# A change to a kernel

A Trainium2 kernel in raw Bass. Each change is traced through the code before it is run; then its result is given, and at the end why.

## The inputs

From the reference program:

~~~python
D_MODEL = 1024
BATCH = 1
SEQ = 256
DEPTH = 2
CHUNK = 64
N_EVEN = (DEPTH + 1) // 2
N_ODD = DEPTH // 2
EPS = 1e-6
NEG_INF = -1e30
HEAD_DIM = 64
A_HEADS = 8
A_KV_HEADS = 2
A_GROUP = A_HEADS // A_KV_HEADS
A_WINDOW = 128
A_WIN_CHUNKS = A_WINDOW // CHUNK
B_HEADS = 8
B_LEFT_CHUNKS = 8
B_MAX_REL = 256
A_Q_W = A_HEADS * HEAD_DIM
A_KV_W = A_KV_HEADS * HEAD_DIM
B_W = B_HEADS * HEAD_DIM
IN_W = A_Q_W + 2 * A_KV_W + 3 * B_W
IN_SPLITS = [A_Q_W, A_Q_W + A_KV_W, A_Q_W + 2 * A_KV_W, A_Q_W + 2 * A_KV_W + B_W, A_Q_W + 2 * A_KV_W + 2 * B_W]
MIX_W = A_Q_W + B_W
C_HEADS = 16
C_Q_LORA = 384
C_KV_LORA = 256
C_NOPE = 64
C_ROPE = 32
C_QK = C_NOPE + C_ROPE
C_V = 64
ROPE_THETA = 10000.0
Q_BLOCK = 128
D_FF = 2816
N_EXPERTS = 8
TOP_K = 2
EXPERT_FF = 3584
kernel_name = "hybrid_chunk_causal_swa_u2_mla_moe"
~~~

The reference program's inputs, by name, type and shape:

~~~text
x: float32 [1, 256, 1024]
ev_attn_norm: float32 [1, 1024]
ev_w_in: float32 [1, 1024, 2304]
ev_a_q_norm: float32 [1, 64]
ev_a_k_norm: float32 [1, 64]
ev_a_sinks: float32 [1, 8]
ev_b_q_norm: float32 [1, 64]
ev_b_k_norm: float32 [1, 64]
ev_b_rel_bias: float32 [1, 8, 513]
ev_w_out: float32 [1, 1024, 1024]
ev_ffn_norm: float32 [1, 1024]
ev_w_gate: float32 [1, 1024, 2816]
ev_w_up: float32 [1, 1024, 2816]
ev_w_down: float32 [1, 2816, 1024]
od_attn_norm: float32 [1, 1024]
od_w_dq: float32 [1, 1024, 384]
od_q_a_norm: float32 [1, 384]
od_w_uq: float32 [1, 384, 1536]
od_w_dkv: float32 [1, 1024, 288]
od_kv_a_norm: float32 [1, 256]
od_w_ukv: float32 [1, 256, 2048]
od_q_norm: float32 [1, 96]
od_k_norm: float32 [1, 96]
od_w_o: float32 [1, 1024, 1024]
od_ffn_norm: float32 [1, 1024]
od_router: float32 [1, 1024, 8]
od_e_gate: float32 [1, 8, 1024, 3584]
od_e_up: float32 [1, 8, 1024, 3584]
od_e_down: float32 [1, 8, 3584, 1024]
~~~

## The kernel

This version passes the check below. Parts that the changes do not touch are left out, as marked.

~~~python
from contextlib import ExitStack
import numpy as np
import concourse.bass as bass
from concourse import mybir
ALU = mybir.AluOpType
ACT = mybir.ActivationFunctionType
AX = mybir.AxisListType
F32 = mybir.dt.float32
F32R = mybir.dt.float32r
I32 = mybir.dt.int32
U32 = mybir.dt.uint32
P = 128
D = 1024
KD = D // P
SEQ = 256
TB = SEQ // P
# ... lines 17 to 20 left out
HD = 64
# ... lines 22 to 28 left out
N_EXP = 8
E_FF = 3584
CAP = 128
CAP_N = 64
# ... lines 33 to 36 left out
NW = 512
# ... lines 38 to 49 left out
E_PIECE = RING * PIECE // E_RING
E_KIND = 8
# ... lines 52 to 59 left out
ROW_BANKS = (1, 3)
# ... lines 61 to 86 left out
C_ID, C_TRI, C_IOTA, C_DIST, C_MASK, C_ROT = 0, 128, 256, 384, 768, 1152
# ... lines 88 to 95 left out
G_ALL = G_CK + 1
# ... lines 97 to 113 left out
    for b, at, keys in ((0, 0, P), (1, P, 2 * P)):
# ... lines 115 to 131 left out
    def add(stage, src, nk, n, place, kind="", c=0):
# ... lines 133 to 148 left out
        for kind, name in (("gate", "w_gate"), ("up", "w_up")):
# ... lines 150 to 158 left out
    for j, (stage, src, nk, n) in enumerate(small):
# ... lines 160 to 163 left out
        at = [first + i for i, (c, _) in enumerate(O_ORDER) if c == j]
# ... lines 165 to 193 left out
    return sum(len(ended_banks(kind, m)) for m in range(n + 1))
# ... lines 195 to 198 left out
def trunk(nc, a, out):
# ... lines 200 to 212 left out
    with ExitStack() as ctx:
        def sb(name, shape, dt=F32):
            return ctx.enter_context(nc.sbuf_tensor(name, shape, dt))
        def sem(name):
            return ctx.enter_context(nc.semaphore(name))
        ring = sb("ring", [P, RING, PIECE])
        beside = sb("beside", [P, E_PIECE])
# ... lines 220 to 226 left out
        hT_hi = sb("hT_hi", [P, KD, SEQ], F32R)
        hT_lo = sb("hT_lo", [P, KD, SEQ], F32R)
        aT_hi = sb("aT_hi", [P, 5, SEQ], F32R)
        aT_lo = sb("aT_lo", [P, 5, SEQ], F32R)
        gs = flat[:, TB * D:TB * D + TB * NW].rearrange("p (t n) -> p t n", t=TB)
        act_t = sb("act_t", [P, TB, NW])
        y = flat[:, TB * D + TB * NW:]
        cst = sb("cst", [P, C_ALL])
        ones = sb("ones", [P, P])
        g_cols = sb("g_cols", [P, G_ALL])
# ... lines 237 to 250 left out
        ident = cst[:, C_ID:C_ID + P]
# ... lines 252 to 258 left out
        gsf = flat[:, TB * D:TB * D + TB * NW]
# ... lines 260 to 288 left out
        bank = [ctx.enter_context(nc.psum_tensor(f"bank{i}", [P, NW], F32)) for i in range(8)]
# ... lines 290 to 312 left out
        h_ready = sem("h_ready")
        first_gained = sem("first_gained")
# ... lines 315 to 387 left out
        def o_place(dst, g):
            m = g % HEADS0
            r = 64 * (m % 2)
            return dst[r:r + 64, m // 2, :]
# ... lines 392 to 406 left out
        def in_copy(i, t):
            n = lin[i]["n"]
            dst, src = dest["in"](t, i, n), bank[4 + 2 * (i % 2) + t][:, 0:n]
            if i == 0:
                dst = dst.rearrange("p (g two d) -> p two g d", two=2, d=HD)
                src = src.rearrange("p (two g d) -> p two g d", two=2, d=HD)
            return dst, src
# ... lines 414 to 425 left out
        def turns_after(p, q):
            if q != p["q0"] + 1:
                return None
            return 0 if p["kind"] == "gate" and p["c"] == 1 else \
                LAST_CHUNK if p["kind"] == "down" and p["c"] == LAST_CHUNK - 1 else None
# ... lines 431 to 447 left out
        idx_next, idx_cur, zero_u = (idx_t[:, i:i + 1] for i in range(3))
# ... lines 449 to 451 left out
        gate_cur, rinv_cur, seen_rows, seen_y = (gates[:, i:i + 1] for i in range(2, 6))
        oh = act_t
        e_hi_at = [w_hi[:, p, :].rearrange("p (a n) -> p a n", a=8) for p in range(SPLITS)]
        e_hi_at += [hT_hi[:, :, CAP:2 * CAP]]
        e_lo_at = [w_lo[:, p, :].rearrange("p (a n) -> p a n", a=8) for p in range(SPLITS)]
# ... lines 457 to 464 stand in the diff
        n_rowsT = flat[:, E_FF:E_FF + NW].rearrange("p (a n) -> p a n", a=4)
        ring_flat = ring[:, :, :].rearrange("p a b -> p (a b)")
        besides = [beside[:, :]] + [w_plain[:, m, 0:E_PIECE] for m in range(2)]
# ... lines 468 to 475 stand in the diff
        xT_halves = [part.rearrange("p (k s) -> p k s", k=KD // 2) for part in (gsf, y)]
        logits_done = sem("logits_done")
        router_ready = sem("router_ready")
# ... lines 479 to 486 left out
        cur_ready = sem("cur_ready")
# ... lines 488 to 498 left out
        n_silu = sem("n_silu")
        n_block = sem("n_block")
        n_hidden = sem("n_hidden")
# ... lines 502 to 514 stand in the diff
        FACTOR = {"in": (NORM, rinv_ready, 1), "dq": (NORM, rinv_ready, 3), "dkv": (NORM, rinv_ready, 3),
                  "uq": (2, lat_rinv, 1), "ukv": (64, lat_rinv, 2)}
        HEAD_SUMS0 = 5
        SPLIT_FIRST = {1: "ffn", 2: "dq"}
# ... lines 519 to 536 left out
        def per_step(s, even, more, unit=1):
            return upto(s, 2 * unit, unit * (more + (1 if even else 2)))
        def after_next(s):
            return s[0], s[1] + 1
        def narrow_arrived(s, even, i):
# ... lines 542 to 554 left out
        def _(sp):
            def load_rows(which):
                if which == "bias":
                    for dst, keys in ((bias0, P), (bias1, 2 * P)):
                        src = bass.AP(a["ev_b_rel_bias"].tensor, MAX_REL + 1 - P,
                                      [[1, P], [2 * MAX_REL + 1, B_HEADS], [1, keys]])
                        sp.dma_start(dst, src).then_inc(braw_loaded, 16)
# ... lines 562 to 573 left out
            for n, p in enumerate(pieces):
# ... lines 575 to 593 left out
                dst = ring[:, p["place"], 0:p["nk"] * p["n"]].rearrange("p (k n) -> p k n", k=p["nk"])
                sp.dma_start(dst, p["src"]).then_inc(arrived[p["place"]], 16)
            def load(e, i, dst, signal, cols=slice(0, E_PIECE)):
                kind, j = ("gate", "up", "down")[i // E_KIND], i % E_KIND
                if kind == "down":
                    src = a["od_e_down"][0, bass.ds(e, 1), :, :].rearrange("o (h p r) n -> p (o h) (r n)", h=2, p=P)
                    src = src[:, j // 4, j % 4 * E_PIECE + cols.start:j % 4 * E_PIECE + cols.stop]
                else:
                    src = a["od_e_" + kind][0, bass.ds(e, 1), j * P:(j + 1) * P, :].rearrange("o p n -> p (o n)")
                sp.dma_start(dst[:, cols], src).then_inc(signal, 16)
# ... lines 604 to 637 left out
            def load_tail(e):
                i, ends = E_PIECES - 1, (0, E_PIECE - 2 * D, E_PIECE - D, E_PIECE)
                for m, signal in enumerate((e_arrived[i % E_RING], *tail_arrived)):
                    load(e, i, e_ring(i), signal, slice(ends[m], ends[m + 1]))
            def load_narrow(s, final=False):
                at = slice(LAST_SLOT, LAST_SLOT + 1) if final else bass.ds(upto(s, 2, 1), 1)
# ... lines 644 to 653 left out
            def load_wide(s):
                e = sp.value_load(ids[0:1, bass.ds(upto(s, 2, 2), 1)], min_val=0, max_val=N_EXP - 1)
# ... lines 656 to 682 left out
        def experts_pe(pe, three, turn_norm):
# ... lines 684 to 687 left out
            def turn_late(t):
                pe.wait_ge(hT_hi_ready, 3 * KD + 2)
                pe.wait_ge(x_added, X_ADDS[3] - TB + t + 1)
                for k in range(KD // 2, KD):
                    at = (k - KD // 2) % (4 if t == 0 else 2) * P
                    b = 2 if t == 0 else (3, 0)[(k - KD // 2) // 2]
                    mm = pe.transpose(bank[b][:, at:at + P], xres[:, t, k * P:(k + 1) * P], ident)
                mm.then_inc(hT_turned, 1)
            def logits(t, ks):
                for k in ks:
                    at = (KD + k) * N_EXP
                    half, kk = divmod(k, KD // 2)
                    mm = pe.matmul(bank[4][:, t * P:(t + 1) * P], xT(half, kk, slice(t * P, (t + 1) * P)),
                                   cst[:, C_DIST + at:C_DIST + at + P], start=(k == 0), stop=(k == KD - 1))
                return mm
            first_half, last_half = range(KD // 2), range(KD // 2, KD)
# ... lines 704 to 707 left out
            pe.wait_ge(hT_hi_ready, 3 * KD + 3)
            logits(0, last_half)
            logits(1, first_half)
            pe.wait_ge(hT_hi_ready, 3 * KD + 4)
            pe.wait_ge(hT_lo_ready, 3 * KD + 1)
# ... lines 713 to 723 left out
            def first_rows():
                pe.wait_ge(first_gained, 1)
                pe.wait_ge(h_ready, 1)
                pe.wait_ge(first_hot, 1)
                for k in range(KD):
                    for t in range(TB):
                        mm = pe.matmul(bank[N_FIRST_BANKS[k // 4]][:, (k % 4) * CAP_N:(k % 4 + 1) * CAP_N],
                                       h[:, t, k * P:(k + 1) * P], oh[:, t, 0:CAP_N], start=(t == 0), stop=(t == 1))
                    if k % 4 == 3:
                        mm.then_inc(rows_turned, 1)
            def place(b=7):
# ... lines 735 to 748 stand in the diff
                return bank[b][:, :].rearrange("p (a n) -> p a n", a=4)
            def quarter(s, n):
                pe.wait_ge(lo_ready, upto(s, EQ, NQ + n + 1))
                for m, u in enumerate(units_at(n)):
                    wh, wl = (at[place_of(n)][:, 4 * m:4 * m + 4, :] for at in (e_hi_at, e_lo_at))
                    kind, k, b = unit_of(u)
                    if kind == "down":
                        half = slice(k % 8 * P, (k % 8 + 1) * P)
                        mm = three(out(D_BANK[b]), eT_hi[:, half], eT_lo[:, half], wh, wl, k == 0, k == 2 * HALF_K - 1)
                    else:
                        mm = three(out((G_BANK if kind == "gate" else U_BANK)[b]), hT_hi[:, k, 0:CAP], hT_lo[:, k, 0:CAP],
                                   wh, wl, k == 0, b in ended_banks(kind, n))
                mm.then_inc(quarter_used, 1)
            def wide(s):
                def turn(g):
                    pe.wait_ge(e_hidden, upto(s, E_UNITS, 4 if g < 3 else E_UNITS))
                    for b in range(4):
                        half, r = divmod(4 * g + b, HALF_K)
                        at = half * HALF_K * P
                        mm = pe.transpose(bank[T_BANK[g % 2]][:, b * P:(b + 1) * P],
                                          ye_act[:, at + r:at + HALF_K * P:HALF_K], ident)
# ... lines 770 to 772 left out
                for n in range(EQ):
                    if n in (0, 2):
                        pe.wait_ge(e_lo, upto(s, 2, n // 2 + 1))
                    if n == 3:
                        pe.wait_ge(gate_taken, per_step(s, False, 1))
                    if n == up0:
                        pe.wait_ge(idx_ready, per_step(s, False, 2))
# ... lines 780 to 786 left out
                    quarter(s, n)
                    if n >= down0 and (n - down0) % 4 == 1 and n + 4 < EQ:
                        turn((n - down0) // 4 + 1)
                    if n == 21:
# ... lines 791 to 798 stand in the diff
                def turn(g):
                    pe.wait_ge(n_hidden, upto(nth, 4, 2 if g == 0 else 4))
                    first, tiles = N_TURNS[g]
                    for b in range(tiles):
                        half, r = divmod(first + b, HALF_K // 2)
                        at = half * HALF_K * P // 2
                        mm = pe.transpose(bank[N_T_BANK[g % 2]][:, b * P:(b + 1) * P],
                                          n_act[:, at + r:at + HALF_K * P // 2:HALF_K // 2], ident)
                    mm.then_inc(n_turned, 1)
                def both(dst, n, left, rights, first, final):
                    for g in range(2):
                        mm = pe.matmul(dst[g * CAP_N:(g + 1) * CAP_N, 0:n], left, rights[g], start=first, stop=final)
                    return mm
                def here(i):
                    if is_beside(s, i):
                        pe.wait_ge(beside_arrived[i - E_RING], 16)
                    else:
                        pe.wait_ge(e_arrived[i % E_RING], narrow_arrived(s, even, i))
# ... lines 817 to 820 left out
                for i in range(2 * E_KIND):
# ... lines 822 to 825 left out
                    if i == E_KIND and opening(s):
                        pe.wait_ge(idx_ready, 1)
                    elif i == E_KIND:
                        pe.wait_ge(y_ready, per_step(s, even, 0))
                        pe.wait_ge(idx_ready, per_step(s, even, 1 if after == "nothing" else 2))
                    held = besides[i - E_RING] if is_beside(s, i) else e_ring(i)
                    w = held.rearrange("p (m g) -> p g m", g=2)
                    left = n_rowsT[:, k % 4, k // 4 * CAP_N:(k // 4 + 1) * CAP_N]
                    for b, (at, n) in enumerate(N_BLOCKS):
                        mm = both(bank[4 * up + b], n, left, [w[:, g, at:at + n] for g in range(2)], k == 0, k == KD - 1)
                        if k == KD - 1 and b < 3:
# ... lines 837 to 845 left out
                    if i == 5 and after == "wide":
                        pe.wait_ge(slot_ready, per_step(s, True, 2))
# ... lines 848 to 850 left out
                for k in range(2 * HALF_K):
# ... lines 852 to 854 left out
                    if after == "nothing" and k >= 2 * HALF_K - 2:
# ... lines 856 to 858 left out
                    left = n_actT[:, k // 2 * P + k % 2 * CAP_N:k // 2 * P + (k % 2 + 1) * CAP_N]
                    at = k * D
                    mm = both(bank[N_D_BANK], NW, left, [ring_flat[:, at + g * NW:at + (g + 1) * NW] for g in range(2)],
                              k == 0, k == 2 * HALF_K - 1)
                    if any((E_UNITS * (j + 1) - 1) // 2 == k for j in range(E_KIND)):
                        mm.then_inc(n_used, 1)
# ... lines 865 to 875 stand in the diff
                narrow((None, pair))
                wide((None, pair))
            pe.wait_ge(route_ready, 1)
            over = pe.value_load(ids[0:1, OVER_AT:OVER_AT + 1], min_val=0, max_val=OVER)
            with pe.Fori(0, over + (WIDES - 1 - PLAIN)) as u:
                narrow((u, PLAIN))
                wide((u, PLAIN))
            narrow((over + (WIDES - 1), 0))
            wide((over + (WIDES - 1), 0))
            narrow((over + WIDES, 0), "nothing")
        @block.tensor
        def _(pe):
            normed = {stage_pieces(s)[0]: n for n, s in enumerate(("in", "ffn", "dq"))}
            def three(dst, hi, lo, whi, wlo, first, final):
                pe.matmul(dst, hi, whi, start=first, stop=False)
                pe.matmul(dst, lo, whi, start=False, stop=False)
                return pe.matmul(dst, hi, wlo, start=False, stop=final)
            def product(q, dst, s_hi, s_lo, ks=None):
# ... lines 894 to 896 left out
                if n in normed:
                    pe.wait_ge(hT_lo_ready, KD * normed[n] + k0 + kn)
                for k in ks or range(k0, k0 + kn):
                    for o in range(0, p["n"], NW):
                        for t in range(TB):
                            m = min(NW, p["n"] - o)
                            at = (k - k0) * p["n"] + o
                            mm = three(dst(t, o // NW)[:, 0:m], s_hi(k, t), s_lo(k, t),
# ... lines 905 to 911 left out
            def flags(p, k):
                if p["kind"] == "rows":
                    return k == 0 and p["c"] == 0, k == p["nk"] - 1 and p["c"] == 1
                if p["kind"] != "down":
                    return k == 0, k == p["nk"] - 1
                lastc = max(x["c"] for x in pieces if x["kind"] == "down")
# ... lines 918 to 922 left out
            def turn_norm(n, banks=range(4)):
                for b in banks:
# ... lines 925 to 928 left out
                    for kk in range(2):
                        for t in range(TB):
                            k = 2 * b + kk
                            at = kk * SEQ + t * P
                            mm = pe.transpose(norm_bank(n, b)[:, at:at + P], xres[:, t, k * P:(k + 1) * P], ident)
                    mm.then_inc(hT_turned, 1)
            def turn_latents(ks, src, of):
                pe.wait_ge(copied_act, of["na"])
                pe.wait_ge(copied_dve, of["nd"])
                for k in ks:
                    for t in range(TB):
                        mm = pe.transpose(lat_at(k)[:, t * P:(t + 1) * P],
                                          src[:, t, (k - ks[0]) * P:(k - ks[0] + 1) * P], ident)
# ... lines 942 to 950 left out
            def o_last_quarter():
# ... lines 952 to 957 left out
                for t in range(TB):
                    for k in (k0, k0 + 1):
                        at = (k - k0) * NW
                        rows = slice(t * P, (t + 1) * P)
                        mm = three(o_bank(j, t)[:, :], hT_hi[:, k, rows], hT_lo[:, k, rows],
# ... lines 963 to 996 left out
            def heads0():
                def turn(u, dst):
                    for t in range(TB):
                        mm = pe.transpose(dst[:, t * P:(t + 1) * P], q_pair(u, t), ident)
                    if turns_k(u):
                        for t in range(TB):
                            mm = pe.transpose(dst[:, SEQ + t * P:SEQ + (t + 1) * P], k_pair(u, t), ident)
# ... lines 1004 to 1009 left out
                for i in range(STEPS0):
# ... lines 1011 to 1038 left out
                    if 0 <= n < HEADS0:
# ... lines 1040 to 1043 left out
                        for m in range(3):
                            mm = pe.transpose(bank[0][:, m * P:(m + 1) * P], pn[:, n % 2, m * P:(m + 1) * P], ident)
# ... lines 1046 to 1059 left out
            def attention(g0, g1):
                for i in range(g0, g1 + 5):
                    if i < g1:
# ... lines 1063 to 1065 left out
                        for j, src in enumerate((qs(0), qs(1), ks(0), ks(1))):
                            mm = pe.transpose(bank[i % 2][0:w, j * P:(j + 1) * P], src, ident)
# ... lines 1068 to 1085 left out
                    if g0 <= j < g1:
# ... lines 1087 to 1089 left out
                        for m in range(3):
                            mm = pe.transpose(bank[6][:, m * P:(m + 1) * P],
                                              pn[:, j % 2, m * P:(m + 1) * P], ident)
# ... lines 1093 to 1107 left out
            def ffn():
                chunks = max(pieces[n]["c"] for n in stage_pieces("ffn")) + 1
                width = [min(NW, D_FF - c * NW) for c in range(chunks)]
                def turn(c):
                    pe.wait_ge(hidden_ready, c + 1)
                    for b in range(width[c] // P):
                        for t in range(TB):
                            at = (b % 2) * SEQ + t * P
                            mm = pe.transpose(bank[2 * (c % 2) + b // 2][:, at:at + P],
                                              act_t[:, t, b * P:(b + 1) * P], ident)
                    mm.then_inc(hidden_turned, 1)
                for n in stage_pieces("ffn"):
                    p = pieces[n]
                    c = p["c"]
                    if p["kind"] == "gate" and c >= 2:
                        pe.wait_ge(hidden_ready, c)
                    if p["kind"] == "up" and c >= 1:
                        pe.wait_ge(aT_lo_ready, c)
                    if p["kind"] == "down":
# ... lines 1127 to 1129 left out
                    base = {"gate": gate_bank(c), "up": 2 - 2 * (c % 2), "down": 4}[p["kind"]]
                    for q in range(p["q0"], p["q1"]):
                        if p["kind"] == "down":
# ... lines 1133 to 1138 left out
                    if p["kind"] == "down" and c < chunks - 2:
# ... lines 1140 to 1147 left out
            pe.transpose(bank[7][:, 0:G_ALL], g_rows, ident[0:G_ALL, 0:G_ALL]).then_inc(gains_turned, 1)
# ... lines 1149 to 1175 left out
        def experts_act(act, link):
# ... lines 1177 to 1189 left out
            act.wait_ge(first_gained, 1)
            link(half_squares(0, 0))
            act.activation(ss[:, 2:2 + TB], ss[:, 0:TB], ACT.Identity, bias=eps[:, 0:1], scale=1.0 / D)
            act.wait_ge(hT_turned, 4 * 3 + 3)
            act.activation(xT(1, slice(0, KD // 2), slice(0, P)), bank[2][:, :].rearrange("p (a n) -> p a n", a=4),
# ... lines 1195 to 1198 left out
            link(half_squares(1, NORM))
            for t in range(TB):
                o = act.activation(rt[:, NORM + t:NORM + t + 1], ss[:, NORM + t:NORM + t + 1], ACT.Sqrt,
# ... lines 1202 to 1210 stand in the diff
                o = act.activation(route[:, 13, t:t + 1], route[:, 12, t:t + 1], ACT.Exp,
                                   scale=rinv[:, NORM + t:NORM + t + 1])
            o.then_inc(e_once, 1)
            def take_gathered(first, banks):
                for m in range(2):
                    act.wait_ge(rows_turned, first + m)
                    act.activation(hT_hi[:, 4 * m:4 * m + 4, 0:CAP],
                                   bank[banks[m]][:, :].rearrange("p (a n) -> p a n", a=4), ACT.Copy)\
                       .then_inc(e_hi, 1)
            act.activation(rt[:, 1:2], eps[:, 0:1], ACT.Silu)
            for m in range(2):
                act.wait_ge(rows_turned, m + 1)
                act.activation(n_rowsT[:, :, m * CAP_N:(m + 1) * CAP_N],
                               bank[N_FIRST_BANKS[m]][:, 0:4 * CAP_N].rearrange("p (a n) -> p a n", a=4), ACT.Copy)\
                   .then_inc(first_rows_half if m == 0 else n_rows, 1)
            act.wait_ge(idx_ready, 1)
            act.activation(cur_pair, next_pair, ACT.Copy).then_inc(gate_taken, 1)
            def take_half_rows(turned, src):
                act.wait_ge(rows_turned, turned)
# ... lines 1230 to 1236 left out
            def next_pair_taken(s, narrow):
                act.wait_ge(y_ready, per_step(s, narrow, 1))
                act.wait_ge(idx_ready, per_step(s, narrow, 2))
                act.activation(cur_pair, next_pair, ACT.Copy).then_inc(gate_taken, 1)
            def wide(s):
# ... lines 1242 to 1246 left out
                for n in range(EQ):
# ... lines 1248 to 1260 left out
                    if n == 73:
                        take_half_rows(per_step(s, False, 2, 2), bank[0])
                act.wait_ge(quarter_used, upto(s, EQ, NQ + EQ))
                act.wait_ge(gate_taken, per_step(s, False, 1))
                act.wait_ge(idx_taken, per_step(s, False, 1))
                for half in range(2):
                    o = act.activation(ye[:, half * NW:(half + 1) * NW], bank[D_BANK[half]][:, :], ACT.Copy,
# ... lines 1268 to 1270 left out
            def narrow(s, after="wide"):
                even = not opening(s)
                nth = after_next(s)
                act.wait_ge(gate_taken, per_step(s, even, 1))
# ... lines 1275 to 1286 left out
                if after == "wide":
                    take_gathered(per_step(s, True, 2, 2) - 1, ROW_BANKS)
                    for n in range(2):
                        split(s, n)
                elif after == "narrow":
                    take_half_rows(per_step(s, even, 2, 2), bank[ROW_BANKS[0]])
                act.wait_ge(n_used, upto(nth, E_PIECES, E_PIECES))
                act.wait_ge(gate_taken, per_step(s, even, 1))
                act.wait_ge(idx_taken, per_step(s, even, 1))
                act.activation(ye[:, 0:NW], bank[N_D_BANK][:, :], ACT.Copy, scale=gate_cur).then_inc(y_ready, 1)
                if after != "nothing":
                    next_pair_taken(s, even)
                if after == "wide":
                    for n in range(2, AHEAD):
                        split(s, n)
            narrow(FIRST, "narrow")
            for pair in range(PLAIN):
                narrow((None, pair))
                wide((None, pair))
            act.wait_ge(route_ready, 1)
            over = act.value_load(ids[0:1, OVER_AT:OVER_AT + 1], min_val=0, max_val=OVER)
            with act.Fori(0, over + (WIDES - 1 - PLAIN)) as u:
                narrow((u, PLAIN))
                wide((u, PLAIN))
            narrow((over + (WIDES - 1), 0))
            wide((over + (WIDES - 1), 0))
            narrow((over + WIDES, 0), "nothing")
        @block.scalar
        def _(act):
# ... lines 1316 to 1321 left out
            def split_to(q1):
                while split[0] < min(q1, NQ):
# ... lines 1324 to 1328 left out
                    elif n == 1 and q - p["q0"] < 3:
                        act.wait_ge(second_arrived[q - p["q0"]], 16)
                    elif n == 1:
                        act.wait_ge(arrived[p["place"]], 16)
                    elif k0 == 0:
# ... lines 1334 to 1341 left out
            def square_sums(n):
# ... lines 1343 to 1351 left out
                act.activation(rt[:, NORM:NORM + TB], ss[:, NORM:NORM + TB], ACT.Sqrt, bias=eps[:, 0:1],
                               scale=1.0 / D).then_inc(norm_sqrt, 1)
            def norm(n):
# ... lines 1355 to 1359 left out
                for k in range(KD):
# ... lines 1361 to 1368 left out
                    act.activation(hT_hi[:, k, :], bank[k // 2][:, (k % 2) * SEQ:(k % 2 + 1) * SEQ], ACT.Copy,
                                   scale=g_cols[:, G_FWD[n] + k:G_FWD[n] + k + 1]).then_inc(hT_hi_ready, 1)
# ... lines 1371 to 1390 left out
            def in_evict(i):
                act.wait_ge(quarter_used, pieces[i]["q1"])
                act.wait_ge(rinv_ready, 1)
                dst, src = in_copy(i, 0)
                act.activation(dst, src, ACT.Copy, scale=rinv[:, NORM:NORM + 1]).then_inc(copied_act, 1)
# ... lines 1396 to 1414 left out
            def heads0():
                act.wait_ge(rows_loaded, 48)
                for i in range(STEPS0):
                    for u in (0, 1) if i == 0 else ():
                        act.wait_ge(qk_turned, 2 * u + 2)
                        src = bank[2 * u]
                        o = act.activation(qT0[:, u, :], src[:, 0:SEQ], ACT.Copy, scale=g_cols[:, G_AQ:G_AQ + 1])
                        if turns_k(u):
                            o = act.activation(kT_of(u), src[:, SEQ:2 * SEQ], ACT.Copy,
                                               scale=g_cols[:, G_AK:G_AK + 1])
# ... lines 1425 to 1442 left out
                    if i in TURN_STEP:
# ... lines 1444 to 1448 left out
                        else:
                            act.activation(qT0[:, u % 2, :], bank[0][:, 0:SEQ], ACT.Copy,
                                           scale=g_cols[:, G_BQ:G_BQ + 1])
                            act.activation(kT_of(u), bank[0][:, SEQ:2 * SEQ], ACT.Copy,
                                           scale=g_cols[:, G_BK:G_BK + 1]).then_inc(qkT_ready, 2)
# ... lines 1454 to 1636 left out
        def rope(eng, v, turned, table, link):
            half = C_ROPE // 2
            n = v.shape[1]
# ... lines 1640 to 1649 left out
        def experts_dve(dve, projection, split_to, link):
            R = lambda i: route[:, i, :].rearrange("p (t e) -> p t e", e=N_EXP)
            def between(j):
                if j == 0:
# ... lines 1654 to 1656 left out
                    dve.tensor_tensor(by_k(router_gained), by_k(router),
                                      g_cols[:, G_FWD[3]:G_FWD[3] + KD].unsqueeze(2).to_broadcast([P, KD, N_EXP]),
# ... lines 1659 to 1662 left out
                    o.then_inc(first_gained, 1)
# ... lines 1664 to 1667 left out
            dve.tensor_reduce(lower, ident[:, CAP_N:], AX.X, ALU.add)
            below = cst[:, C_IOTA:C_IOTA + N_EXP].unsqueeze(1).to_broadcast([P, TB, N_EXP])
            link(dve.tensor_scalar(R(14), below, -float(N_EXP), None, ALU.add))
            wide = lambda v: v.unsqueeze(2).to_broadcast([P, TB, N_EXP])
            raw = bank[4][:, 0:TB * P].rearrange("p (t c) -> p t c", t=TB)[:, :, 0:N_EXP]
            dve.wait_ge(logits_done, 1)
            for n, (src, hot, top) in enumerate(((raw, 2, 10), (R(3), 4, 11))):
# ... lines 1675 to 1682 left out
                link(dve.tensor_tensor(R(hot), R(14), wide(first), ALU.is_equal))
# ... lines 1684 to 1692 left out
            iota = cst[:, C_IOTA:C_IOTA + CAP]
            dve.wait_ge(first_gained, 1)
            dve.wait_ge(h_ready, 1)
            dve.wait_ge(norm_sqrt, 4)
            for t in range(TB):
                o = dve.tensor_scalar(oh[:, t, 0:CAP].rearrange("p (b n) -> p b n", b=2),
                                      iota[:, 0:CAP_N].unsqueeze(1).to_broadcast([P, 2, CAP_N]),
# ... lines 1700 to 1711 left out
            def take_placed(b=7):
                dve.tensor_scalar(idx_next, bank[b][:, 0:1], NOBODY, None, ALU.add)
                dve.tensor_copy(next_pair, bank[b][:, 1:3]).then_inc(idx_ready, 1)
            def take_halves_placed(b=7):
                dve.tensor_scalar(idx_next, bank[b][:, 0:1], 2.0, lower, ALU.mult, ALU.add)
                dve.tensor_copy(next_pair, bank[b][:, 1:3]).then_inc(idx_ready, 1)
            def take_gathered(first, banks):
                for m in range(2):
                    dve.wait_ge(e_hi, first + m)
                    dve.tensor_tensor(hT_lo[:, 4 * m:4 * m + 4, 0:CAP],
                                      bank[banks[m]][:, :].rearrange("p (a n) -> p a n", a=4),
                                      hT_hi[:, 4 * m:4 * m + 4, 0:CAP].bitcast(F32), ALU.subtract).then_inc(e_lo, 1)
# ... lines 1724 to 1729 left out
            link(dve.tensor_scalar(narrow_by, rank, WIDES - 0.5, float(CAP - CAP_N), ALU.is_gt, ALU.mult))
            link(dve.tensor_tensor(cnt[:, 7, :], cnt[:, 0, :], narrow_by, ALU.add))
            link(dve.tensor_scalar(cnt[:, 1, :], cnt[:, 7, :], float(CAP) + 0.5, None, ALU.is_gt))
# ... lines 1733 to 1739 left out
            def next_cur(s, narrow, last=False):
                at = bass.ds(LAST_SLOT if last else upto(s, 2, 2 if narrow else 3), 1)
                dve.tensor_copy(pick_t[:, :, 1:2], gate_t[:, :, at])
                dve.tensor_copy(cur[:, :].unsqueeze(2), pos_t[:, :, at]).then_inc(cur_ready, 1)
                dve.wait_ge(cur_ready, per_step(s, narrow, 1))
            def placed_again(s, narrow):
                dve.wait_ge(placed, per_step(s, narrow, 2))
                dve.wait_ge(gate_taken, per_step(s, narrow, 1))
                dve.wait_ge(idx_taken, per_step(s, narrow, 1))
            def half_slot():
                for t in range(TB):
                    o = dve.tensor_scalar(oh[:, t, 0:CAP].rearrange("p (b n) -> p b n", b=2),
                                          iota[:, 0:CAP_N].unsqueeze(1).to_broadcast([P, 2, CAP_N]),
                                          cur[:, t:t + 1], None, ALU.is_equal)
                o.then_inc(slot_ready, 1)
            def full_slot():
                for t in range(TB):
                    o = dve.tensor_scalar(oh[:, t, 0:CAP], iota, cur[:, t:t + 1], None, ALU.is_equal)
                o.then_inc(slot_ready, 1)
            def wide(s, final=False):
# ... lines 1760 to 1788 left out
            def narrow(s, after="wide"):
                even = not opening(s)
                nth = after_next(s)
                if opening(s):
                    dve.wait_ge(sorted_ready, 1)
                elif s[0] is not None:
# ... lines 1795 to 1800 stand in the diff
                elif after == "narrow":
                    next_cur(s, False)
                    half_slot()
                    placed_again(s, False)
# ... lines 1805 to 1813 left out
                if after == "wide":
                    take_gathered(upto(s, 2, 1), ROW_BANKS)
# ... lines 1816 to 1819 left out
            narrow(FIRST, "narrow")
            for pair in range(PLAIN):
                narrow((None, pair))
                wide((None, pair))
            dve.wait_ge(route_ready, 1)
            over = dve.value_load(ids[0:1, OVER_AT:OVER_AT + 1], min_val=0, max_val=OVER)
            with dve.Fori(0, over + (WIDES - 1 - PLAIN)) as u:
                narrow((u, PLAIN))
                wide((u, PLAIN))
            narrow((over + (WIDES - 1), 0))
            wide((over + (WIDES - 1), 0), final=True)
            narrow((over + WIDES, 0), "nothing")
        @block.vector
        def _(dve):
# ... lines 1834 to 1854 left out
            def norm(n):
                if n == 0:
                    dve.wait_ge(gains_turned, 1)
                    link(dve.tensor_copy(g_cols[:, :], bank[7][:, 0:G_ALL]))
                    dve.tensor_scalar(g_cols[:, G_AQ:G_AQ + 1], g_cols[:, G_AQ:G_AQ + 1], HD ** -0.5, None, ALU.mult)
                    dve.tensor_scalar(g_cols[:, G_BQ:G_BQ + 1], g_cols[:, G_BQ:G_BQ + 1], HD ** -0.5, None, ALU.mult)\
                       .then_inc(gain_cols_ready, 1)
                    dve.wait_ge(gain_cols_ready, 1)
                for k in range(KD):
# ... lines 1864 to 1867 left out
                    dve.wait_ge(hT_hi_ready, KD * n + 2 * (k // 2) + 2)
                    dve.scalar_tensor_tensor(hT_lo[:, k, :], bank[k // 2][:, (k % 2) * SEQ:(k % 2 + 1) * SEQ],
                                             g_cols[:, G_FWD[n] + k:G_FWD[n] + k + 1], hT_hi[:, k, :].bitcast(F32),
# ... lines 1871 to 1901 left out
            def in_evict(i):
                dve.wait_ge(quarter_used, pieces[i]["q1"])
                dst, src = in_copy(i, 1)
                dve.tensor_scalar(dst, src, rinv[:, NORM + 1:NORM + 2], None, ALU.mult).then_inc(copied_dve, 1)
# ... lines 1906 to 2066 left out
            def ffn():
                for n in stage_pieces("ffn"):
# ... lines 2069 to 2074 left out
                    if p["kind"] == "up":
# ... lines 2076 to 2082 left out
                    if p["kind"] == "down" and c < ffn_chunks - 2:
# ... lines 2084 to 2113 left out
            def lat_low(ks):
                for k in ks:
                    dve.wait_ge(lat_hi, (2, 2, 3, 5, 5)[k])
                    col = G_QA + k
                    dve.scalar_tensor_tensor(aT_lo[:, k, :], lat_at(k), g_cols[:, col:col + 1],
# ... lines 2119 to 2201 left out
        def _(pool):
# ... lines 2203 to 2235 left out
            def row_sum(dst, src, tmp):
                link(pool.tensor_tensor(tmp[:, :, 0:4], src[:, :, 0:4], src[:, :, 4:8], ALU.add))
                link(pool.tensor_tensor(tmp[:, :, 4:6], tmp[:, :, 0:2], tmp[:, :, 2:4], ALU.add))
                return pool.tensor_tensor(dst.unsqueeze(2), tmp[:, :, 4:5], tmp[:, :, 5:6], ALU.add)
# ... lines 2240 to 2262 left out
            pool.dma_start(acf[:, 0:D], a["od_ffn_norm"].to_broadcast([P, D])).then_inc(gain_row_loaded, 16)
            pool.dma_start(router.rearrange("p (k e) -> p k e", e=N_EXP),
                           a["od_router"][0].rearrange("(k p) e -> p k e", p=P)).then_inc(gain_row_loaded, 16)
            pool.wait_ge(gain_row_loaded, 32)
            for t in range(TB):
# ... lines 2268 to 2276 stand in the diff
            w1, w2 = route[:, 15, 0:TB], route[:, 15, TB:2 * TB]
            pool.memset(gate_t[:, :, N_EXP:], 0.0)
            pool.memset(pos_t[:, :, N_EXP:], -1.0)
# ... lines 2280 to 2282 left out
            pool.tensor_tensor(R(6), R(2), wide(w1), ALU.mult)
            link(pool.tensor_tensor(R(9), R(4), wide(w2), ALU.mult))
# ... lines 2285 to 2293 left out
            def by_slot(dst, src, nt):
# ... lines 2295 to 2301 left out
                return pool.tensor_tensor(dst.unsqueeze(3), v[:, :, :, 0:1], v[:, :, :, 1:2], ALU.add)
            link(by_slot(pos_t[:, :, 0:N_EXP], [R(8)[:, t, :] for t in range(TB)], TB))
            by_slot(gate_t[:, :, 0:N_EXP], [R(6)[:, t, :] for t in range(TB)], TB).then_inc(sorted_ready, 1)
            pool.wait_ge(sorted_ready, 1)
            pool.wait_ge(idx_ready, 1)
            pool.tensor_copy(idx_cur, idx_next).then_inc(idx_taken, 1)
            link(by_slot(ids_f[:, 0:N_EXP].unsqueeze(1), [iota_e], 1))
# ... lines 2309 to 2315 stand in the diff
                link(pool.memset(cnt[:, 2, :], 0.0))
                for e in range(1, N_EXP):
                    link(pool.tensor_tensor(cnt[:, 2, e:e + 1], cnt[:, 2, e - 1:e], cnt[:, 1, e - 1:e], ALU.add))
                at = 2 * WIDES + 1
# ... lines 2320 to 2322 left out
                for o in range(OVER):
# ... lines 2324 to 2331 left out
                    pool.tensor_scalar(pos_t[:, :, slot], pos_t[:, :, slot], -float(CAP), None, ALU.add)
                    link(pool.tensor_tensor(R(9), R(6), pick, ALU.mult))
                    link(row_sum(gate_t[:, :, slot], R(9), R(3)))
                    pool.tensor_copy(gate_t[:, :, slot + 1], gate_t[:, :, slot])
                    link(pool.tensor_tensor(cnt[:, 3, :], cnt[:, 3, :], cst[:, C_IOTA:C_IOTA + N_EXP], ALU.mult))
# ... lines 2337 to 2347 stand in the diff
                pool.indirect_dma_start(to, bass.IndirectOffsetOnAxis(ap=idx_cur, axis=0), results, None,
# ... lines 2349 to 2369 stand in the diff
                else:
                    exchanged(s, even)
            narrow(FIRST, "narrow")
            for pair in range(PLAIN):
                narrow((None, pair))
                wide((None, pair))
            with pool.Fori(0, over + (WIDES - 1 - PLAIN)) as u:
                narrow((u, PLAIN))
                wide((u, PLAIN))
            narrow((over + (WIDES - 1), 0))
            wide((over + (WIDES - 1), 0))
            narrow((over + WIDES, 0), "nothing")
# ... lines 2382 to 2385 left out
def kernel(**inputs):
# ... lines 2387 to 2393 left out
    for name, v in given.items():
        arrays[f"in_{name}_dram"] = v
        args[name] = nc.dram_tensor(f"in_{name}_dram", v.shape, mybir.dt.from_np(v.dtype), kind="ExternalInput").ap()
    out = nc.dram_tensor("out_0_dram", (1, SEQ, D), F32, kind="ExternalOutput").ap()
# ... lines 2398 to 2400 left out
~~~

## The check

Each version is built for the chip and then run in the instruction-level simulator with its race detector on. The run must end, and the outputs must be finite and agree with the reference within bounds. A version can fail by a data race, a semaphore race, a deadlock, NaN or inf, wrong values, a read of memory that it has not written, or a refusal by the build. The simulator fills memory that was never written with NaN and refuses most reads of bytes that still belong to an earlier tile. The race detector takes semaphore waits and drains, with what follows from them, as order. Queue order serves between TensorE's matmuls and transposes, except in the row-tile case below; on another engine it does not order a compute instruction's write after an earlier compute instruction's read, whatever the distance. It also counts as data races, when nothing orders them, two engines on one PSUM bank and 32-partition quadrant, reads included; two matmuls from different row tiles of one tiling mode into one bank and quadrant; and two Pool instructions in which different Q7 cores both read or both write the same 16 partitions, the cores being counted from each operand's start partition. A wait on an engine's compute instruction covers its earlier compute instructions. Most reads of SBUF or PSUM bytes last written under another tensor's name are refused, padding included.

## Change 1, to the kernel above

~~~diff
--- before.py
+++ after.py
@@ -457,8 +457,7 @@
         e_lo_at += [hT_lo[:, :, CAP:2 * CAP]]
         eT_hi = aT_hi[:, :, :].rearrange("p a n -> p (a n)")
         eT_lo = aT_lo[:, :, :].rearrange("p a n -> p (a n)")
-        he = h[:, 0, :]
-        ye = h[:, 1, :]
+        ye = beside[:, 0:D]
         ye_act = flat[:, 0:E_FF]
         n_act = flat[:, 0:E_FF // 2]
         n_actT = flat[:, E_FF // 2:E_FF]
@@ -468,8 +467,6 @@
         key, rank, narrow_by = (cnt[:, i, :] for i in (4, 5, 6))
         higher = kr[:, :, :].rearrange("p t n -> p (t n)").rearrange("p (e f) -> p e f", e=N_EXP)
         spread = ones[:, :].rearrange("p (t j e) -> p t j e", t=TB, j=N_EXP)
-        h_rows = nc.dram_tensor("h_rows", (SEQ, D), F32, kind="Internal").ap()
-        h_halves = h_rows.rearrange("s (b d) -> (s b) d", b=2)
         out_halves = out[0].rearrange("s (b d) -> (s b) d", b=2)
         router = cst[:, C_DIST:C_DIST + KD * N_EXP]
         router_gained = cst[:, C_DIST + KD * N_EXP:C_DIST + 2 * KD * N_EXP]
@@ -502,13 +499,11 @@
         n_turned = sem("n_turned")
         n_actT_ready = sem("n_actT_ready")
         sorted_ready = sem("sorted_ready")
-        h_stored = sem("h_stored")
         x_stored = sem("x_stored")
         placed = sem("placed")
         idx_ready = sem("idx_ready")
         idx_taken = sem("idx_taken")
         gate_taken = sem("gate_taken")
-        gathered = sem("gathered")
         rows_turned = sem("rows_turned")
         y_ready = sem("y_ready")
         scattered = sem("scattered")
@@ -735,14 +730,18 @@
                 for t in range(TB):
                     mm = pe.matmul(bank[b][:, 0:3], oh[:, t, 0:CAP], pick_t[:, t, :], start=(t == 0), stop=(t == 1))
                 mm.then_inc(placed, 1)
-            def turn_half_rows(dst):
-                for b in range(4):
-                    mm = pe.transpose(dst[:, b * P:(b + 1) * P], he[:, b * P:(b + 1) * P], ident)
+            def slot_half_rows(dst):
+                for k in range(KD):
+                    at = k % 4 * P + k // 4 * CAP_N
+                    for t in range(TB):
+                        mm = pe.matmul(dst[:, at:at + CAP_N], h[:, t, k * P:(k + 1) * P], oh[:, t, 0:CAP_N],
+                                       start=(t == 0), stop=(t == 1))
                 mm.then_inc(rows_turned, 2)
-            def turn_rows(banks):
+            def slot_rows(banks):
                 for k in range(KD):
-                    mm = pe.transpose(bank[banks[k // 4]][:, (k % 4) * P:(k % 4 + 1) * P],
-                                      he[:, k * P:(k + 1) * P], ident)
+                    for t in range(TB):
+                        mm = pe.matmul(bank[banks[k // 4]][:, (k % 4) * P:(k % 4 + 1) * P],
+                                       h[:, t, k * P:(k + 1) * P], oh[:, t, 0:CAP], start=(t == 0), stop=(t == 1))
                     if k % 4 == 3:
                         mm.then_inc(rows_turned, 1)
             def out(b):
@@ -791,8 +790,7 @@
                         pe.wait_ge(slot_ready, per_step(s, False, 2))
                         place()
                     if n == 72:
-                        pe.wait_ge(gathered, per_step(s, False, 1, 16))
-                        turn_half_rows(bank[0])
+                        slot_half_rows(bank[0])
             def narrow(s, after="wide"):
                 even = not opening(s)
                 nth = after_next(s)
@@ -865,11 +863,10 @@
                     if k % 8 == 2 and k + 8 < 2 * HALF_K + 4:
                         turn(k // 8 + 1)
                     if k == 20 and after != "nothing":
-                        pe.wait_ge(gathered, per_step(s, even, 1, 16))
                         if after == "wide":
-                            turn_rows(ROW_BANKS)
+                            slot_rows(ROW_BANKS)
                         else:
-                            turn_half_rows(bank[ROW_BANKS[0]])
+                            slot_half_rows(bank[ROW_BANKS[0]])
             first_rows()
             narrow(FIRST, "narrow")
             for pair in range(PLAIN):
@@ -1202,9 +1199,6 @@
                                    bias=ss[:, 2 + t:3 + t], scale=1.0 / D)
             o.then_inc(norm_sqrt, 1)
             act.activation(rt[:, 0:1], eps[:, 0:1], ACT.Exp)
-            act.wait_ge(first_gained, 1)
-            act.wait_ge(h_ready, 1)
-            act.dma_start(h_rows.rearrange("(t p) d -> p t d", p=P), h[:, :, :]).then_inc(h_stored, 16)
             act.wait_ge(mask_ready, 1)
             act.wait_ge(rinv_ready, 4)
             for t in range(TB):
@@ -1795,6 +1789,7 @@
                     dve.wait_ge(spare_ready, 1)
                 if after == "wide":
                     next_cur(s, True)
+                    dve.wait_ge(rows_turned, per_step(s, True, 1, 2))
                     full_slot()
                     placed_again(s, True)
                     take_placed()
@@ -2268,9 +2263,6 @@
                 pool.wait_ge(x_added, X_ADDS[3] - TB + t + 1)
                 o = pool.tensor_tensor(h[:, t, NW:], xres[:, t, NW:], acf[:, NW:D], ALU.mult)
             o.then_inc(h_ready, 1)
-            def gather(dst, src):
-                pool.indirect_dma_start(dst, None, src, bass.IndirectOffsetOnAxis(ap=idx_next, axis=0),
-                                        bounds_check=src.shape[0] - 1, oob_is_err=False).then_inc(gathered, 16)
             link(pool.memset(zero_u, 0))
             R = lambda i: route[:, i, :].rearrange("p (t e) -> p t e", e=N_EXP)
             wide = lambda v: v.unsqueeze(2).to_broadcast([P, TB, N_EXP])
@@ -2309,7 +2301,6 @@
             pool.tensor_copy(ids[0:1, 0:N_EXP], ids_f[0:1, 0:N_EXP]).then_inc(ids_ready, 1)
             over = pool.value_load(ids[0:1, OVER_AT:OVER_AT + 1], min_val=0, max_val=OVER)
             pool.wait_ge(x_stored, 16)
-            pool.wait_ge(h_stored, 16)
             def spares():
                 link(pool.tensor_tensor(R(1), R(8), narrow_by.unsqueeze(1).to_broadcast([P, TB, N_EXP]), ALU.add))
                 link(pool.tensor_scalar(R(1), R(1), 1.0 - CAP, None, ALU.add))
@@ -2337,11 +2328,6 @@
                     link(row_sum(ids_f[:, slot:slot + 1], cnt[:, 3:4, :], cnt[:, 0:1, :]))
                     link(pool.tensor_copy(ids_f[:, slot + 1:slot + 2], ids_f[:, slot:slot + 1]))
                 pool.tensor_copy(ids[0:1, at:SLOTS], ids_f[0:1, at:SLOTS]).then_inc(spare_ready, 1)
-            def fetch(s, even, dst, rows):
-                pool.wait_ge(idx_ready, per_step(s, even, 2))
-                pool.wait_ge(rows_turned, per_step(s, even, 1, 2))
-                pool.tensor_tensor(seen_rows, g_cols[:, 0:1], g_cols[:, 0:1], ALU.add)
-                gather(dst, rows)
             def add(s, even, to, results):
                 pool.wait_ge(y_ready, per_step(s, even, 1))
                 pool.tensor_tensor(seen_y, g_cols[:, 0:1], g_cols[:, 0:1], ALU.add)
@@ -2349,21 +2335,16 @@
                                         bounds_check=to.shape[0] - 1, oob_is_err=False, compute_op=ALU.add)\
                     .then_inc(scattered, 16)
             def exchanged(s, even):
-                pool.wait_ge(gathered, per_step(s, even, 1, 16))
+                pool.wait_ge(idx_ready, per_step(s, even, 2))
                 pool.wait_ge(scattered, per_step(s, even, 1, 16))
                 pool.tensor_tensor(idx_cur, idx_next, zero_u, ALU.add).then_inc(idx_taken, 1)
             def wide(s):
-                fetch(s, False, he[:, 0:NW], h_halves)
                 if starts(s):
                     spares()
                 add(s, False, out[0], ye)
                 exchanged(s, False)
             def narrow(s, after="wide"):
                 even = not opening(s)
-                if after == "wide":
-                    fetch(s, even, he, h_rows)
-                elif after == "narrow":
-                    fetch(s, even, he[:, 0:NW], h_halves)
                 add(s, even, out_halves, ye[:, 0:NW])
                 if after == "nothing":
                     pool.wait_ge(scattered, per_step(s, even, 1, 16))
~~~

### Trace

1. Hunks in order.
- `he` goes. `ye` moves from `h[:, 1, :]` to `beside[:, 0:D]`.
- The DRAM tensors `h_rows` and `h_halves` go, with semaphores `h_stored` and `gathered`.
- `turn_half_rows` and `turn_rows` become `slot_half_rows` and `slot_rows`: matmuls of `h` against the one-hot `oh`, into the same destinations, with the same totals on `rows_turned`.
- Two PE waits on `gathered` go: at `n == 72` of wide (bank 0) and at `k == 20` of narrow (banks 1 and 3).
- ACT loses its waits on `first_gained` and `h_ready` and its store of `h`.
- DVE gains a wait on `rows_turned` before `full_slot()` in narrow with after "wide".
- Pool loses `gather`, `fetch` and the `h_stored` wait. `exchanged` waits on `idx_ready` in place of `gathered`.

2. Is the half-row layout unchanged? Before, indices from `take_halves_placed` were 2*token + lower. Partitions 0-63 of `he` held columns 0:512 of the tokens and partitions 64-127 held columns 512:1024. After the transpose, column b*128 + c held element b*128 + p of token c for c < 64, and element 512 + b*128 + p for c at or above 64. Now `at = k % 4 * P + k // 4 * CAP_N`. k = 0 gives 0, k = 3 gives 384, k = 4 gives 64 and k = 7 gives 448. k = 4 puts elements 512.. at columns 64:128. The layouts agree, and eight spans of 64 fill exactly 512 columns.

3. Full rows: k = 0..3 go to bank 1 and k = 4..7 to bank 3, each 128 columns wide. Output [p, j] is the sum over tokens of h[token, k*128 + p] * oh[token, j], which is the transposed gather. An empty slot column now yields zeros, which are finite. `take_gathered` views each bank as 4 by 128, as before.

4. Accumulation bits: `start=(t == 0)` clears the bank's bits, which the Trainium skill's PSUM page describes as bits and not data. Each group is two adjacent matmuls, so an earlier span is already complete when the next start clears bits. t = 1 finds its own columns set by t = 0 and adds. The operands are F32 in SBUF with 128 partitions each, the form `first_rows` already uses. Legal, and no group is left open.

5. Does `h` survive until the last step? Its former expert-phase overwriters were the gathers into `he` and ACT's writes to `ye`, which together covered both halves of `h`. Both writers are gone from it. The first reads in `first_rows` wait on `first_gained` and `h_ready`, and later PE reads follow those waits.

6. Does `oh` survive from `place()` to the row matmuls, and is it overwritten only after them? After the opening one-hot, the writers are `half_slot` and `full_slot` on DVE. Counts of `rows_turned`: `first_rows` gives 2, FIRST at k = 20 gives 4, narrow (None,0) gives 6, wide (None,0) at n = 72 gives 8.
- Narrow (None,0) on DVE waits `per_step(s, True, 1, 2)` = 0 + 2*(1+1) = 4, so FIRST's reads are over before `full_slot()`.
- Wide (None,0) on DVE overwrites `oh` for its half slot. The printed lines show no `rows_turned` wait there. However, DVE has just ended narrow with `take_gathered(upto(s, 2, 1), ROW_BANKS)`, which waits on `e_hi`. ACT raises `e_hi` only after waiting on `rows_turned` for both banks (5 and 6). That chain closes it.
- The dynamic loop's first narrow waits 4*1 + 4 = 8, which is the wide step's slot rows. Its later trips and the last pair use the same formula.
- The final narrow has after "nothing" and makes no slot.
- FIRST's own `half_slot` against `first_rows`: both accesses predate the change. Its ordering through `placed` lies partly in left-out lines.
Whether left-out DVE lines write `act_t` columns 0:128 elsewhere in the expert phase cannot be seen. The printed activations go to `flat`.

7. Can the new DVE wait deadlock? For value 4, PE must reach k = 20 of FIRST, which needs the turned activations. DVE's share of FIRST comes earlier in its own program, and ACT's does not depend on narrow (None,0). For value 8, PE needs `lo_ready` up to quarter n = 72 of wide. The left-out body of DVE's wide has to supply any DVE share before the dynamic loop's first narrow starts. No printed line makes PE's k = 20 or n = 72 depend on the next slot's `slot_ready`.

8. `ye` in `beside`. The expert weights come into it by SP, and PE waits `beside_arrived[i - E_RING]` for 16. A fixed 16 fits one load only, in the opening step. ACT's first write to `ye` follows `n_used` at the full E_PIECES count, so PE's reads and the load behind them are ordered. One row of `gate` is E_FF = 3584 elements wide and fills E_PIECE columns, so 0:1024 is in bounds. Writer and scatter reader both use the name `beside`. Later ACT writes wait on `idx_taken`, which Pool raises after `scattered`. No overlap.

9. Pool after `fetch` is gone. `exchanged` reads `idx_next` after `idx_ready`: FIRST waits for 2, narrow (None,0) for 3, wide (None,0) for 4. DVE overwrites `idx_next` only after `idx_taken`. Does the scatter see Pool's own write of `idx_cur`? `add` waits `y_ready`, and ACT raises it after waiting `idx_taken`. This holds without `fetch`.

10. `spares()` can now start earlier, since `fetch` had waited idx_ready 4 before it. It reads `narrow_by` and `cnt`, which DVE computes before its narrow(FIRST). Pool already waited idx_ready 2 and 3, raised by later DVE instructions, which covers them. Its slots begin at `2 * WIDES + 1`. DVE in the first wide reads slot 3, and later dynamic steps wait `spare_ready`. Some of its lines are left out, but the printed ones show no clash.

11. PSUM reuse without `gathered`. Banks 1 and 3 at k = 20 were gate banks; their readers finish before `n_hidden` 4, on which `turn(1)` at k = 2 waits. Bank 0 at n = 72 follows `turn` at n = 69, which waits `e_hidden` for all units. Bank 7: DVE reads the placement before raising the next `slot_ready`, and PE waits for that before the next `place()`. `up` waits `idx_ready` too. The N_T_BANK and T_BANK values are unseen.

12. ACT's removed `h_ready` wait: its later write to `n_rowsT` waits `rows_turned`, which follows PE's own `h_ready` wait. `first_gained` is still waited on earlier in ACT. All printed uses of `gathered` and `h_stored` are gone.

13. Weighing. No printed line leads to a fault. The riskiest new access is the later read of `oh` by the slot matmuls against DVE's next slot. It is closed by `dve.wait_ge(rows_turned, per_step(s, True, 1, 2))` on one side and by the `e_hi` wait in `take_gathered` on the other. What remains is unseen use of `act_t` or `beside`, and unseen bank choices. The forecast is a pass.

Verdict before the run: it passes the check (chance of passing: 82 in 100).

### Result

The version passed the check. It also gave the right result on a Trainium2 chip.

## Why change 1 passed

A near version failed with a data race:

~~~text
RaceCondition: Single-core race (core 0)
READ(act_t) without proper synchronization with prior op WRITE(act_t) which is DVE instruction #602, but this READ is only synchronized with DVE instructions through #599.
Prior Instruction I-10615 : DVE TensorScalarPtr wait:S[cur_ready]>=2 out=[dt.float32@act_t_set:[[1024, 128], [1, 128]]] in=[dt.float32@cst_set+256:[[1290, 128], [1, 128]], dt.float32@cur_set:[[2, 128], [1, 1]]] op0=AluOpType.is_equal reverse0=False op1=AluOpType.bypass reverse1=False apply_transpose=False is_tensor_scalar_addr=False is_scalar_tensor_tensor=False is_tensor_tensor_scan=False negate_second_output=False 
[cut]
~~~

From that version to this one:

~~~diff
--- before.py
+++ after.py
@@ -1790,4 +1790,5 @@
                 if after == "wide":
                     next_cur(s, True)
+                    dve.wait_ge(rows_turned, per_step(s, True, 1, 2))
                     full_slot()
                     placed_again(s, True)
~~~

The easiest break is the one-hot `oh`, an alias of `act_t`. In the passing kernel the rows came from `he`, filled by a gather, so printed per-slot reads of `oh` on PE ended with `place()`, and `dve.wait_ge(placed, ...)` covered them. After the change, `slot_half_rows` reads `oh` again at `k == 20`, after `placed` has been raised.

In FIRST, DVE calls `half_slot()` and, in the printed lines, waits on no row-turn signal afterwards. Its next slot write is `full_slot()` in narrow (None, 0), where `per_step(s, True, 1)` gives `cur_ready` 2. The near version's message names exactly that write: DVE #602, `wait:S[cur_ready]>=2`, 128 columns. The message does not name the reader. It is likely FIRST's `slot_half_rows`, ordered only through DVE #599 and so open to finding the next slot's one-hot.

The added wait asks for `rows_turned` 4: 2 from `first_rows` and 2 from FIRST's `slot_half_rows`. In the dynamic loop's first narrow it asks for 8, which covers the wide step's read at `n == 72`. The wide step's own overwrite is behind `take_gathered`: `e_hi` follows ACT's waits for 5 and 6.

The deciding rule is the check's: an overwrite needs a wait that covers the other engine's read. The code supplies the counts.

The trace in hindsight. The forecast was right. Step 6 decided it: it counted `rows_turned` as 2, 4, 6, 8, found the waits for 4 and 8 before `full_slot()`, and closed the wide step through `e_hi`. Step 11 rested on left-out values: the `turn` "at n = 69" needs `down0`, and the turn banks were not printed. Steps 6 and 7 left open FIRST's `half_slot` against `first_rows`, unseen uses of `act_t`, and DVE's hidden share of the wide step. Step 10 left part of `spares()` open. The pass settles these for the simulator's check, and the chip run gave the right result.

To carry over. When a gather is replaced by matmuls that read a one-hot again, that one-hot lives past its placement signal: check that each later overwrite waits for the new last reader, with the count worked out at the first, a middle and the last step.
